# Hybrid block: RWKV, RG-LRU and retention mixers, then gated FFN

A Trainium2 kernel in Tile, and a series of changes to it. Each change is traced through the code, then its result is given.

Three token mixers run in the order of `SCHEDULE` in pool `mp`, and their outputs are split into float32r high and low parts in `HH` and `HL` for the output projection. The FFN works in pool `fa`: the projection loop stores three half blocks and four differences per block pair as forms in `FAH`, `FAL`, `HH` and `HL`, and each of 11 `gate_up` calls runs seven `product` passes on TensorE, applies the gate on ScalarE and VectorE, and stores four transposed blocks in the DRAM tile `hscr`. Pool `fp` then takes over the memory of `fa`; `load_h` reads `hscr` in 11 chunks of four blocks, `down` splits weights through rings of `RAW`, `RW2`, `WH` and `WL` pieces, and adds the products into `X1`, and `down_last` does the last chunk with the final norm. Semaphores come from the recorded tile accesses, and a tile's bytes pass to a later pool only after every access to that tile.

## The inputs

The reference program's inputs, by name, type and shape:

~~~text
x: float32 [1, 512, 2048]
positions: int32 [1, 512]
norm1_g: float32 [1, 2048]
w_in: float32 [1, 2048, 6080]
tshift_mu: float32 [1, 2752]
rwkv_w0: float32 [1, 768]
rwkv_w2: float32 [1, 96, 768]
rwkv_a0: float32 [1, 768]
rwkv_a2: float32 [1, 96, 768]
rwkv_g2: float32 [1, 256, 768]
rwkv_k_k: float32 [1, 768]
rwkv_k_a: float32 [1, 768]
rwkv_r_k: float32 [1, 12, 64]
rwkv_ln_g: float32 [1, 768]
rwkv_ln_b: float32 [1, 768]
w_in_vres: float32 [0, 2048, 64]
tshift_mu_vres: float32 [0, 64]
rwkv_v0: float32 [0, 768]
rwkv_v2: float32 [0, 64, 768]
lru_conv_w: float32 [1, 4, 512]
lru_conv_b: float32 [1, 512]
lru_wa: float32 [1, 8, 64, 64]
lru_ba: float32 [1, 512]
lru_wx: float32 [1, 8, 64, 64]
lru_bx: float32 [1, 512]
lru_lambda: float32 [1, 512]
ret_gn_g: float32 [1, 768]
w_out: float32 [1, 2048, 2048]
norm2_g: float32 [1, 2048]
ffn_w_gate: float32 [1, 2048, 5632]
ffn_w_up: float32 [1, 2048, 5632]
ffn_w_down: float32 [1, 5632, 2048]
final_norm_g: float32 [2048]
~~~

## The kernel

This version passes the check below. Parts that the changes do not touch are left out, as marked.

~~~python
from contextlib import ExitStack
import numpy as np
import concourse.bass as bass
import concourse.tile as tile
from concourse import mybir
from concourse._compat import with_exitstack
F32 = mybir.dt.float32
F32R = mybir.dt.float32r
I32 = mybir.dt.int32
AF = mybir.ActivationFunctionType
ALU = mybir.AluOpType
AX = mybir.AxisListType
T = 512
D = 2048
KT = 16
DFF = 5632
TA = 256
NCT = DFF // 128
AW = 768
NORM_EPS = 1e-6
A_GN_EPS = 64e-5
C_GN_EPS = 1e-5
EC = float(np.exp(-0.5))
GELU_C = float(np.sqrt(2.0 / np.pi))
CHUNKS = [4] * 11
NS = 12
NFA = 4
NU = DFF // 512
PAR = [("g1", 16), ("g2", 16), ("mu_r", 6), ("mu_k", 6), ("mu_v", 6), ("mu_wd", 1), ("mu_ad", 1),
# ... lines 30 to 32 left out
PO = {}
# ... lines 34 to 37 left out
NPAR = _o
CST = [("ident", 128), ("mD", 1), ("bd1", 128), ("mask", 128), ("maskr", 128),
       ("zero", 64), ("bd2", 2), ("invf", 1), ("sgn", 1), ("qec", 1), ("hec", 1),
       ("kdec", 6), ("g128", 3)]
CO = {}
# ... lines 43 to 46 left out
NCST = _o
NC1 = 129
SCHEDULE = [('p', 0), ('q', 0), ('p', 1), ('r', 0), ('t', 0), ('u', 0), ('q', 1), ('r', 1), ('B', 0), ('C', 0), ('D', 0), ('t', 1), ('u', 1), ('i', 0), ('j', 0), ('g', 0), ('p', 2), ('q', 2), ('p', 3), ('cg', 0), ('e', 0), ('r', 2), ('cg', 1), ('f', 0), ('k', 0), ('t', 2), ('q', 3), ('B', 1), ('C', 1), ('D', 1), ('r', 3), ('u', 2), ('t', 3), ('u', 3), ('i', 1), ('B', 2), ('C', 2), ('j', 1), ('g', 1), ('p', 4), ('q', 4), ('e', 1), ('r', 4), ('p', 5), ('f', 1), ('k', 1), ('D', 2), ('cg', 2), ('t', 4), ('q', 5), ('cg', 3), ('u', 4), ('B', 3), ('r', 5), ('t', 5), ('u', 5), ('i', 2), ('C', 3), ('D', 3), ('qk', 0), ('s', 0), ('j', 2), ('qk', 1), ('s', 1), ('g', 2), ('cv', 0), ('qk', 2), ('e', 2), ('h', 0), ('s', 2), ('cg', 4), ('cv', 1), ('f', 2), ('n', 0), ('cg', 5), ('k', 2), ('cv', 2), ('h', 1), ('o', 0), ('n', 1), ('h', 2), ('o', 1), ('n', 2), ('o', 2)]
# ... lines 50 to 63 left out
HEAD = [("wd", 0), ("ad", 0), ("gd", 0), ("gd", 1)]
W_ORDER = a_tiles()
W_IDX = {t: i for i, t in enumerate(W_ORDER)}
Y_ORDER = [6, 7, 8, 9, 0, 1, 2, 3, 4, 5, 10, 11, 12, 13, 14, 15]
Y_SLOT = list(range(12, 22)) + list(range(23, 29))
O_CT = [ct for j in range(8) for ct in (j, j + 8)]
O_PIECES = [(O_CT[i], q) for i, q in ((0, 0), (0, 1), (0, 2), (1, 0), (1, 1), (1, 2), (0, 3), (1, 3))]
O_PIECES += [(ct, q) for ct in O_CT[2:] for q in range(4)]
D_START = [sum(CHUNKS[:i]) for i in range(len(CHUNKS))]
def pi_parts(x, bits, n):
    parts = []
    for _ in range(n):
        e = int(np.floor(np.log2(abs(x))))
        q = 2.0 ** (e - bits + 1)
        p = float(np.trunc(x / q) * q)
        parts.append(p)
        x -= p
    return parts, x
@with_exitstack
def hybrid_block(ctx: ExitStack, tc: tile.TileContext, A: dict, out: bass.AP, dbg=None):
    nc = tc.nc
    V, S, G, PE = nc.vector, nc.scalar, nc.gpsimd, nc.tensor
    cp = ctx.enter_context(tc.tile_pool(name="cp", bufs=1))
    wp = ctx.enter_context(tc.tile_pool(name="wp", bufs=1))
    hp = ctx.enter_context(tc.tile_pool(name="hp", bufs=1))
    dp = ctx.enter_context(tc.tile_pool(name="dp", bufs=1, space=bass.MemoryType.DRAM))
    pp = ctx.enter_context(tc.tile_pool(name="pp", bufs=1, space=bass.MemoryType.PSUM))
    cst = cp.tile([128, NC1], F32, name="cst")
    par = cp.tile([128, NPAR], F32, name="par")
    drv = cp.tile([128, 116], F32, name="drv")
    pT = [cp.tile([128, 8], F32, name=f"pT{q}") for q in range(4)]
    RAW = wp.tile([128, 2, 1024], F32, name="RAW")
    WH = wp.tile([128, 4, 512], F32R, name="WH")
    WL = wp.tile([128, 4, 512], F32R, name="WL")
    HH = hp.tile([128, KT, T], F32R, name="HH")
    HL = hp.tile([128, KT, T], F32R, name="HL")
    bank = [pp.tile([128, 512], F32, name=f"bank{i}") for i in range(8)]
    yscr = dp.tile([16, 128, T], F32, name="yscr") if dbg is None else dbg
    bscr = dp.tile([3, 128, T], F32, name="bscr")
    gscr = dp.tile([6, 128, T], F32, name="gscr")
    rscr = dp.tile([2, 128, T], F32, name="rscr")
    scrA = dp.tile([3, 32, 64, 64], F32, name="scrA")
    scrX = dp.tile([3, 64, 1024], F32, name="scrX")
    scrN = dp.tile([3, 32, 1024], F32, name="scrN")
    x1scr = dp.tile([KT, 128, T], F32, name="x1scr")
    hscr = dp.tile([NCT, 128, T], F32, name="hscr")
    def c(name):
        o, n = CO[name]
        return cst[:, o:o + n] if o < NC1 else cs2[:, o - NC1:o - NC1 + n]
    def p(name, j=0):
        return par[:, PO[name] + j:PO[name] + j + 1]
    ident = c("ident")
    def tt(o, a, b, op, eng=None):
        (eng or V).tensor_tensor(out=o, in0=a, in1=b, op=op)
    def ts(o, a, s1, op0, s2=None, op1=None, eng=None):
        if s2 is None:
            (eng or V).tensor_scalar(out=o, in0=a, scalar1=s1, scalar2=None, op0=op0)
        else:
            (eng or V).tensor_scalar(out=o, in0=a, scalar1=s1, scalar2=s2, op0=op0, op1=op1)
    def stt(o, a, s, b, op0, op1, **kw):
        V.scalar_tensor_tensor(out=o, in0=a, scalar=s, in1=b, op0=op0, op1=op1, **kw)
    def act(o, a, f, scale=1.0, bias=0.0, **kw):
        S.activation(out=o, in_=a, func=f, scale=scale, bias=bias, **kw)
    MUL, ADD, SUB, MAX, MIN = ALU.mult, ALU.add, ALU.subtract, ALU.max, ALU.min
    def split(raw, hi, lo):
        S.copy(out=hi, in_=raw)
        tt(lo, raw, hi.bitcast(F32), SUB)
    def mm3(o, wh, wl, xh, xl, first, last, **kw):
        PE.matmul(o, wh, xh, start=first, stop=False, **kw)
        PE.matmul(o, wh, xl, start=False, stop=False, **kw)
        PE.matmul(o, wl, xh, start=False, stop=last, **kw)
    def mm(o, l, r, start=True, stop=True):
        PE.matmul(o, l, r, start=start, stop=stop)
    mixers = ExitStack()
    mp = mixers.enter_context(tc.tile_pool(name="mp", bufs=1))
    M = mp.tile([128, 45 * 512], F32, name="M")
    LR = mp.tile([128, 3, 2, T], F32R, name="LR")
    adT = mp.tile([128, T], F32, name="adT")
    LW = mp.tile([128, 256], F32, name="LW")
    WLH = mp.tile([128, 256], F32R, name="WLH")
    WLL = mp.tile([128, 256], F32R, name="WLL")
    def sl(i, n=1):
        i -= (i > 9) + (i > 33) + (i > 44)
        return M[:, i * 512:(i + n) * 512]
    SM = cp.tile([128, 4, 32], F32, name="SM")
    rB = mp.tile([128, T], F32, name="rB")
    zn = mp.tile([128, 256], F32, name="zn")
    cs2 = mp.tile([128, NCST - NC1], F32, name="cs2")
    VT = mp.tile([128, T], F32, name="VT")
    VSt = mp.tile([128, 2, 1024], F32, name="VSt")
    ZB = mp.tile([128, 256], F32, name="ZB")
    ring = {"sm": 0, "gn": 0, "raw": 0, "w": 0, "mm": 0, "proj": 0, "cv": 0}
    def nxt(k, n):
        v = ring[k]
        ring[k] = (v + 1) % n
        return v
    def mmb():
        return bank[2 + nxt("mm", 2)]
    def gnb():
        return bank[4 + nxt("gn", 2)]
    def rsqrt(y, v, w):
        h, t = w
        ts(h.bitcast(I32), v.bitcast(I32), 1, ALU.logical_shift_right)
        ts(y.bitcast(I32), h.bitcast(I32), -1.0, MUL, 1597463007.0, ADD)
        ts(h, v, -0.5, MUL)
        for _ in range(3):
            if v.shape[-1] == 1:
                stt(t, y, h, y, MUL, MUL)
            else:
                tt(t, h, y, MUL)
                tt(t, t, y, MUL)
            stt(y, t, 1.5, y, ADD, MUL)
    def head_rsqrt(sq, rhs, n, mmb, floor=None, eps=None):
        return head_rsqrt_bcast(sq, head_rsqrt_stat(sq, rhs, n, mmb, floor, eps), mmb)
    def smalls(n, kn=None):
        kn = nxt("sm", 2) if kn is None else kn
        return (SM[:, kn, 8 * u:8 * u + n] for u in range(4))
    def head_rsqrt_stat(sq, rhs, n, mmb, floor=None, eps=None, kn=None):
        nt = sq.shape[-1] // 128
        v, y, h, t = smalls(nt * n, kn)
        b = mmb()
        for i in range(nt):
            mm(b[:, i * n:(i + 1) * n], sq[:, i * 128:(i + 1) * 128], rhs)
        if eps is None:
            ts(v, b[:, 0:nt * n], floor, MAX)
        else:
            ts(v, b[:, 0:nt * n], eps, ADD)
        rsqrt(y, v, (h, t))
        return y
    def head_rsqrt_bcast(sq, y, mmb):
        nt = sq.shape[-1] // 128
        m = y.shape[-1]
        S.copy(out=sq.rearrange("p (a j) -> p a j", a=m),
               in_=y.rearrange("p (a o) -> p a o", o=1).broadcast_to([128, m, nt * 128 // m]))
        b = mmb()
        for i in range(nt):
            PE.transpose(b[:, i * 128:(i + 1) * 128], sq[:, i * 128:(i + 1) * 128], ident)
        return b
# ... lines 202 to 250 left out
    def rnd(o, a, inv):
        ts(o, a, float(inv), MUL)
        ts(o, o, magic, ADD)
        ts(o, o, -magic, ADD)
# ... lines 255 to 293 left out
    def shift(o, ps, name, j, v=None):
        m = PO[name] + j
        v = VT if v is None else v
        with tc.high_priority():
            tt(v, ps, rB, MUL)
            act(o, v, AF.Copy, scale=om[:, m - mu0:m - mu0 + 1])
            stt(o[:, 1:T], v[:, 0:T - 1], par[:, m:m + 1], o[:, 1:T], MUL, ADD)
# ... lines 301 to 312 left out
    KB = sl(10, 2).rearrange("p (c x) -> p c x", c=8)
    def v8(ap):
        return ap.rearrange("p (c x) -> p c x", c=8)
    def pers(q):
        o = 12 + 11 * q
        return [v8(sl(o + 2, 2)), v8(sl(o, 2))], v8(sl(o + 4, 2)), v8(sl(o + 6, 2)), v8(sl(o + 8, 2)), v8(VSt[:, q, :])
    masks = [c(n).rearrange("p (o x) -> p o x", o=1).broadcast_to([128, 4, 128]) for n in ("mask", "maskr")]
    def rkv(pr):
        return (sl(i + 45 * (pr % 2)) for i in range(3))
    def rwkv_proj(pr):
        sr, sk, sv = rkv(pr)
        with tc.high_priority() if pr > 1 else ExitStack():
            (G if pr else nc.sync).dma_start(out=LW, in_=A["lora"][pr, :, 0:256])
        shift(sk, proj("k", pr) if pr else first, "mu_k", pr)
        shift(sr, proj("r", pr), "mu_r", pr)
        shift(sv, proj("v", pr), "mu_v", pr)
# ... lines 329 to 369 left out
    def rwkv_keys(pr):
        q = pr % 2
        LS, SZ, HT, VU, VS = pers(q)
# ... lines 373 to 391 left out
    def rwkv_scores(pr):
        g, q = pr // 2, pr % 2
        LS, SZ, HT, VU, VS = pers(q)
# ... lines 395 to 421 left out
    def rwkv_turn(pr):
        HT = pers(pr % 2)[2]
        for h in range(2):
            b = mmb()
            for cc in range(4):
                ch = 4 * h + cc
                PE.transpose(b[:, cc * 128:(cc + 1) * 128], KB[:, ch, :], ident)
            S.copy(out=HT[:, 4 * h:4 * h + 4, :], in_=b.rearrange("p (c x) -> p c x", c=4))
    w45 = sl(7, 2)
    X11 = [w45[64 * e:64 * e + 32, :].rearrange("p (u c) -> p u c", u=32) for e in range(2)]
    QS = [w45[64 * e + 32:64 * e + 64, :].rearrange("p (u c) -> p u c", u=32) for e in range(2)]
    def rwkv_inverse(g):
        AT = sl(10, 2)[0:64, :].rearrange("p (s t) -> p s t", s=32)
        XT = sl(3, 2)[0:64, :].rearrange("p (c t) -> p c t", c=32)
        TM = sl(5, 2)[0:64, :].rearrange("p (c t) -> p c t", c=32)
# ... lines 437 to 452 left out
        for q in range(2):
            SZ = pers(q)[1]
# ... lines 455 to 460 left out
    def rwkv_join(g):
        for q in range(2):
            SZ = pers(q)[1]
# ... lines 464 to 471 left out
        for q in range(2):
            SZ = pers(q)[1]
# ... lines 474 to 481 left out
    def rwkv_chain(g):
        P_ = [pers(q) for q in range(2)]
# ... lines 484 to 490 left out
        for ch in range(8):
            fb = bank[4 + 2 * (ch % 2)]
            F = fb[:, 0:256].rearrange("p (q x) -> p q x", q=2)
            Z = bank[5][:, 256:512].rearrange("p (q x) -> p q x", q=2)
            nb = bank[5][:, 0:256].rearrange("p (q x) -> p q x", q=2)
            for q in range(2):
                LS, SZ, HT, VU, VS = P_[q]
# ... lines 498 to 511 left out
            if ch < 7:
                for q in range(2):
                    VS = P_[q][4]
                    for e in range(2):
                        r = hv[e]
                        if ch > 0:
                            stt(VS[r, ch + 1, r], VS[r, ch, r], pT[(2 * g + q) % 4][r, ch:ch + 1], nb[r, q, r], MUL, ADD)
                        else:
                            V.tensor_copy(out=VS[r, ch + 1, r], in_=nb[r, q, r])
            for q in range(2):
# ... lines 522 to 526 left out
    def rwkv_out(g):
        load_gate(2 * g + 1)
        for q in range(2):
# ... lines 530 to 534 left out
            tt(v8(y), v8(y), v.rearrange("p (c o) -> p c o", o=1).broadcast_to([128, 8, 64]), SUB)
            act(bank[6], y, AF.Square)
            V.tensor_reduce(out=v, in_=v8(bank[6]), op=ADD, axis=AX.X)
            ts(v, v, 1.0 / 64, MUL, A_GN_EPS, ADD)
            rsqrt(rs, v, (h, t))
            tt(v8(y), v8(y), rs.rearrange("p (c o) -> p c o", o=1).broadcast_to([128, 8, 64]), MUL)
    def load_gate(pr):
        G.dma_start(out=GL, in_=A["lora"][pr, :, 256:512])
    def rwkv_store(g, qs=(1,)):
        for q in qs:
# ... lines 545 to 550 left out
            b = mmb()
            split(GL, WLH, WLL)
            for i in range(2):
                cs = slice(128 * i, 128 * i + 128)
                mm3(b, WLH[:, cs], WLL[:, cs], LR[:, 1 + i, 0, :], LR[:, 1 + i, 1, :], i == 0, i == 1)
            tt(y, y, b, MUL)
            nc.sync.dma_start(out=yscr[pr], in_=y)
# ... lines 558 to 560 left out
    GL = mp.tile([128, 256], F32, name="GL")
    LB = mp.tile([128, 256], F32, name="LB")
    xc, tr, ti, la, th, lt, gx, g2 = (sl(34 + i) for i in range(8))
    lb = LB
    def rglru_conv(j):
        with tc.high_priority():
            G.dma_start(out=lb, in_=A["lrub"][j])
        ps = proj("bx", j)
        with tc.high_priority():
            tt(VT, ps, rB, MUL)
            act(xc, VT, AF.Identity, scale=p("cw3", j), bias=p("cb", j))
            for d in (1, 2, 3):
                stt(xc[:, d:T], VT[:, 0:T - d], p(f"cw{3 - d}", j), xc[:, d:T], MUL, ADD)
    def rglru_scan(j):
        ob = bank[7]
        mm(ob, lb[:, 0:128], xc)
        act(tr, ob, AF.Sigmoid, bias=p("ba", j))
        mm(ob, lb[:, 128:256], xc)
        act(ti, ob, AF.Sigmoid, bias=p("bx", j))
        act(th, tr, AF.Tanh, scale=c4[:, j:j + 1])
        act(lt, tr, AF.Exp, scale=nc8[:, j:j + 1])
        act(lt, lt, AF.Copy, scale=0.5, bias=0.5)
        stt(la, th, 1.0, lt, ADD, MUL)
# ... lines 584 to 599 left out
    def rglru_gate(j):
        gx = tr
        ps = proj("bg", j)
        with tc.high_priority():
            tt(gx, ps, rB, MUL)
        act(g2, gx, AF.Square)
        ts(g2, g2, 0.044715, MUL, 1.0, ADD)
        tt(g2, g2, gx, MUL)
        act(g2, g2, AF.Tanh, scale=GELU_C)
        stt(g2, g2, 1.0, gx, ADD, MUL)
        stt(g2, g2, 0.5, xc, MUL, MUL)
        nc.sync.dma_start(out=yscr[6 + j], in_=g2)
    def ret_gate(j):
        early = SCHEDULE.index(("cg", j)) < SCHEDULE.index(("qk", 0))
        t, s2 = (sl(34 + 2 * (j % 2)), sl(35 + 2 * (j % 2))) if early else (sl(45), sl(29 + j % 2))
        ps = proj("cg", j)
        with tc.high_priority():
            tt(VT, ps, rB, MUL)
            act(t, VT, AF.Tanh, scale=0.5)
            stt(s2, t, 1.0, VT, ADD, MUL)
# ... lines 620 to 622 left out
        elif j in gates:
            o = sl(23 + j)
            stt(o, o, hgn[:, j:j + 1], s2, MUL, MUL)
            if dbg is not None:
                nc.sync.dma_start(out=yscr[10 + j], in_=o)
        else:
            gates[j] = s2
    gates = {}
    cosT, sinT = adT, sl(41)
    SS = [(sl(1), sl(2)), (sl(3), sl(4)), (sl(10), sl(11))]
    KD = [sl(0), sl(5), sl(7)]
    QD = [sl(39), sl(6), sl(8)]
    DT = [sl(45), sl(46), sl(45)]
    vT = [sl(i).rearrange("p (c x) -> p c x", c=4) for i in (46, 47, 38, 40, 34, 36)]
    def blocks(ap):
        return ap.rearrange("p (c x) -> p c x", x=128)
    def over(ap, n):
        return ap.rearrange("p (o x) -> p o x", o=1).broadcast_to([128, n, ap.shape[-1]])
    def ret_qk(pi):
# ... lines 642 to 645 left out
        for n, name in enumerate(("cq", "ck")):
            a, x = sl(34 + 4 * (pi % 2) + 2 * n), sl(35 + 2 * n)
            ps = proj(name, pi)
            with tc.high_priority():
                tt(a, ps, rB, MUL)
            for blk in range(4):
                src = blk ^ 1
# ... lines 653 to 674 left out
    def ret_v(pi):
        ring["cv"] = 1
        vb = (bank[0], bank[7])
        for i4 in range(4):
            with tc.high_priority():
                r = RAW[:, nxt("raw", 2), :]
                nc.sync.dma_start(out=r, in_=A["w_cv"][pi, i4])
                pcs = []
                for u in range(2):
                    w = nxt("w", 4)
                    split(r[:, u * 512:(u + 1) * 512], WH[:, w, :], WL[:, w, :])
                    pcs.append(w)
            for u in range(2):
                for kk in range(2):
                    k = 4 * i4 + 2 * u + kk
                    wc = slice(256 * kk, 256 * kk + 256)
                    for i in range(4):
                        cs = slice(128 * i, 128 * i + 128)
                        mm3(vb[i // 2][:, 256 * (i % 2):256 * (i % 2) + 256], HH[:, k, cs], HL[:, k, cs],
                            WH[:, pcs[u], wc], WL[:, pcs[u], wc], k == 0 and i % 2 == 0, k == KT - 1 and i % 2 == 1)
        sm = SM[:, nxt("sm", 2), 0:8]
        with tc.high_priority():
            for i in range(4):
                for e in range(2):
# ... lines 699 to 704 left out
    def ret_banks(pi):
        return (bank[4], bank[5]) if pi < 2 else (bank[6], bank[7])
    def ret_heads(pi):
        b = mmb()
# ... lines 709 to 725 left out
    def ret_norm(pi):
        for e in range(2):
            ob, sq = ret_banks(pi)[e], sl(35 + 2 * e)
            v, rs, hh, tt_ = smalls(4)
            for j in range(4):
                cs = slice(128 * j, 128 * j + 128)
                act(sq[:, cs], ob[:, cs], AF.Square, accum_out=v[:, j:j + 1])
            ts(v, v, 1.0 / 128, MUL, C_GN_EPS, ADD)
            rsqrt(rs, v, (hh, tt_))
            for j in range(4):
                cs = slice(128 * j, 128 * j + 128)
                act(sq[:, cs], ob[:, cs], AF.Copy, scale=rs[:, j:j + 1])
    def ret_out(pi):
        for e in range(2):
# ... lines 740 to 747 left out
            if h not in gates:
                gates[h] = None
                S.copy(out=o, in_=b)
            else:
                stt(o, b, hgn[:, h:h + 1], s2, MUL, MUL)
                if dbg is not None:
# ... lines 754 to 785 left out
    for kind, j in SCHEDULE:
# ... lines 787 to 789 left out
        if kind == "n":
            for k in ((0, 1, 2, 3), (4, 5, 6, 7), (8, 9))[j]:
                G.dma_start(out=sl(Y_SLOT[k]), in_=yscr[Y_ORDER[k]])
    for k in range(KT):
        with tc.high_priority():
            split(sl(Y_SLOT[k]), HH[:, k, :], HL[:, k, :])
    mixers.close()
    fa = ExitStack()
    ap_ = fa.enter_context(tc.tile_pool(name="fa", bufs=1))
    RB = [ap_.tile([128, 2048], F32, name=f"RB{i}") for i in range(7)]
    FAH = ap_.tile([128, NFA, 7, 256], F32R, name="FAH")
    FAL = ap_.tile([128, NFA, 7, 256], F32R, name="FAL")
    E_, H_, X_, G_ = (ap_.tile([128, 2, T], F32, name=n) for n in ("E", "H", "X2", "G1"))
    RAWb = RAW.rearrange("p a b -> p (a b)")
    acc = E_[:, 0, :]
    def form(hl, j):
        if j < NFA:
            return (FAH, FAL)[hl][:, j, :, :]
        i = (j - NFA) * 1792
        return (HH, HL)[hl].rearrange("p k t -> p (k t)")[:, i:i + 1792].rearrange("p (f t) -> p f t", f=7)
    def fslot(i):
        if i < 2:
            return tuple(w[:, 2 * i:2 * i + 2, :].rearrange("p a b -> p (a b)") for w in (WH, WL))
        return tuple(w.rearrange("p k t -> p (k t)")[:, 7168:8192] for w in (HH, HL))
    def wpieces1(src):
        r = RAW[:, nxt("raw", 2), :]
        pcs = []
        with tc.high_priority():
            nc.sync.dma_start(out=r, in_=src)
            for u in range(2):
                w = nxt("w", 4)
                split(r[:, u * 512:(u + 1) * 512], WH[:, w, :], WL[:, w, :])
                pcs += [(WH[:, w, i * 128:(i + 1) * 128], WL[:, w, i * 128:(i + 1) * 128]) for i in range(4)]
        return pcs
    FORM_OF = (0, 2, 1, None, 3, 4, 5, 6)
    def form_sums(F):
        q = F.rearrange("p (s t) -> p s t", t=256)
        tt(q[:, 4:6, :], q[:, 1:2, :].broadcast_to([128, 2, 256]), q[:, 3::-3, :], SUB)
        tt(q[:, 6, :], q[:, 0, :], q[:, 4, :], SUB)
        tt(q[:, 7, :], q[:, 2, :], q[:, 6, :], SUB)
    def form_put(j, F, d, s_):
        q = F.rearrange("p (s t) -> p s t", t=256)
        hi, lo = form(0, j), form(1, j)
        S.copy(out=hi[:, d, :], in_=q[:, s_, :])
        tt(lo[:, d, :], q[:, s_, :], hi[:, d, :].bitcast(F32), SUB)
    ring.update(raw2=0, rawl=0, last=0, w2=0, fs=0, ft=0, dn=0, wo=0, h=0, st=0, tr=0)
    ob = {}
    late = []
    sq = H_
    for n, (ct, q) in enumerate(O_PIECES):
        if n % 2 == 0:
            pcs = wpieces1(A["w_out"][n // 2])
        if q == 0:
            xi = G_[:, nxt("h", 2), :]
            nc.sync.dma_start(out=xi, in_=A["xT"][ct])
            ob[ct] = ((bank[0], bank[1], bank[4], bank[5])[nxt("wo", 4)], xi)
        for kk in range(4):
            k = 4 * q + kk
            w = pcs[n % 2 * 4 + kk]
            mm3(ob[ct][0], w[0], w[1], HH[:, k, :], HL[:, k, :], k == 0, k == KT - 1)
        if q == 3:
            b, x1 = ob[ct]
            tt(x1, x1, b, ADD)
            nc.sync.dma_start(out=x1scr[ct], in_=x1)
            if ct == 0:
                act(acc, x1, AF.Square)
            else:
                act(sq[:, ct % 2, :], x1, AF.Square)
                tt(acc, acc, sq[:, ct % 2, :], ADD)
            j = ct % 8
            F = RB[(0, 1, 2, 3, 4, 5, 6, 3)[j]]
            act(F[:, 512 * (ct // 8):512 * (ct // 8) + 512], x1, AF.Copy, scale=p("g2", ct))
            if ct >= 8:
                form_sums(F)
                if j < NFA:
                    form_put(j, F, slice(0, 1), slice(0, 1))
                    form_put(j, F, slice(1, 7), slice(2, 8))
                else:
                    late.append((j, F))
    for d, s_ in ((0, 0), (1, 2), (4, 5), (3, 4), (5, 6), (2, 3), (6, 7)):
        for j, F in late:
            form_put(j, F, slice(d, d + 1), slice(s_, s_ + 1))
    rq = head_rsqrt_stat(acc, c("mD"), 1, mmb, eps=NORM_EPS)
    rh, r2h = drv[:, 0:4], drv[:, 4:8]
    ts(rh, rq, 0.5, MUL)
    tt(r2h, rq, rh, MUL)
    blocks = ((RB[0], RB[1]), (RB[4], RB[5]), (RB[2], RB[3]), (RB[6], RAWb))
    def gate_up(u):
        b11, b21, b12, b22 = blocks
        with tc.high_priority():
            for t_, m, half in ((b11, 0, 0), (b21, 0, 1), (b12, 1, 0), (b22, 1, 1)):
                for i in range(2):
                    nc.sync.dma_start(out=t_[i], in_=A["w_gu"][u, m, half, i])
        bA, bB, bC, bD = ((bank[i], bank[i + 1]) for i in (0, 2, 4, 6))
        def piece(b_, jj):
            return b_[jj // 2][:, 1024 * (jj % 2):1024 * (jj % 2) + 1024]
        def product(raw, f, bs, first, add=None):
            for jj in range(4):
                wh, wl = fslot(nxt("fs", 3))
                with tc.high_priority():
                    split(piece(raw, jj), wh, wl)
                    if add:
                        tt(piece(add[0], jj), piece(add[0], jj), piece(add[1], jj), ADD)
                for t in range(2):
                    tk = slice(128 * t, 128 * t + 128)
                    for i in range(2):
                        j, cs = 2 * jj + i, slice(512 * i, 512 * i + 512)
                        mm3(bs[t], form(0, j)[:, f, tk], form(1, j)[:, f, tk], wh[:, cs], wl[:, cs],
                            first and j == 0, j == 7, skip_group_check=not first)
        two = range(2)
        hp_ = tc.high_priority
        product(b11, 0, bA, True, (b11, b12))
        with hp_():
            for t in two:
                S.copy(out=E_[:, t, :], in_=bA[t])
        product(b21, 1, bA, False, (b12, b22))
        with hp_():
            for t in two:
                act(G_[:, t, :], bA[t], AF.Tanh, scale=rh[:, t:t + 1])
                stt(G_[:, t, :], G_[:, t, :], 1.0, bA[t], ADD, MUL)
        product(b12, 4, bB, True)
        product(b11, 3, bC, True, (b11, b22))
        product(b11, 5, bA, True, (b21, b11))
        with hp_():
            for t in two:
                tt(E_[:, t, :], bA[t], E_[:, t, :], SUB)
                tt(H_[:, t, :], bB[t], E_[:, t, :], ADD)
                tt(X_[:, t, :], bC[t], H_[:, t, :], ADD)
        product(b21, 2, bD, True)
        with hp_():
            for t in two:
                tt(H_[:, t, :], bD[t], H_[:, t, :], SUB)
                act(bD[t], H_[:, t, :], AF.Tanh, scale=rh[:, 2 + t:3 + t])
                stt(H_[:, t, :], bD[t], 1.0, H_[:, t, :], ADD, MUL)
                stt(X_[:, t, :], H_[:, t, :], r2h[:, 2 + t:3 + t], X_[:, t, :], MUL, MUL)
        product(b22, 6, bC, False)
        with hp_():
            for t in two:
                tt(E_[:, t, :], bC[t], E_[:, t, :], ADD)
                stt(G_[:, t, :], G_[:, t, :], r2h[:, t:t + 1], E_[:, t, :], MUL, MUL)
        with hp_() if u < NU - 1 else ExitStack():
            for f in range(4):
                b = bB[nxt("tr", 2)]
                for t in range(4):
                    PE.transpose(b[:, 128 * t:128 * t + 128], (G_, X_)[t // 2][:, t % 2, 128 * f:128 * f + 128], ident)
                st = H_[:, nxt("st", 2), :]
                S.copy(out=st, in_=b)
                S.dma_start(out=hscr[4 * u + f], in_=st)
    for u in range(NU):
        gate_up(u)
    fa.close()
    fp = ctx.enter_context(tc.tile_pool(name="fp", bufs=1, reuse_waits="tile"))
    GH, GLo = [None] * NS, [None] * NS
    def hslots(r):
        for i in r:
            GH[i] = fp.tile([128, T], F32R, name=f"GH{i}")
            GLo[i] = fp.tile([128, T], F32R, name=f"GLo{i}")
    hslots(range(4))
    FT = fp.tile([128, 4, T], F32, name="FT")
    acc = fp.tile([128, T], F32, name="acc")
    WH2 = fp.tile([128, 3, 512], F32R, name="WH2")
    RW2 = fp.tile([128, 4, 512], F32, name="RW2")
    WL2 = fp.tile([128, 3, 512], F32R, name="WL2")
    X1 = fp.tile([128, KT, T], F32, name="X1")
    hslots(range(4, NS))
    RAWs = [RAW[:, i // 2, 512 * (i % 2):512 * (i % 2) + 512] for i in range(4)]
    def wpieces(src):
        raws = [RW2[:, i, :] for i in range(4)] + RAWs
        whs = [WH[:, i, :] for i in range(4)] + [WH2[:, i, :] for i in range(3)]
        wls = [WL[:, i, :] for i in range(4)] + [WL2[:, i, :] for i in range(3)]
        n = src.shape[-1]
        pcs = []
        with tc.high_priority():
            r = raws[nxt("raw2", 8)][:, 0:n]
            nc.sync.dma_start(out=r, in_=src)
            for u in range(n // 512):
                w = nxt("w2", 7)
                split(r[:, u * 512:(u + 1) * 512], whs[w], wls[w])
                pcs += [(whs[w][:, i * 128:(i + 1) * 128], wls[w][:, i * 128:(i + 1) * 128]) for i in range(4)]
        return pcs
    def load_h(ci, n):
        for i, ct in enumerate(range(D_START[ci], D_START[ci] + n)):
            f = FT[:, nxt("ft", 4), :]
            slot = ct % NS
            with tc.high_priority():
                (nc.sync if ci else S).dma_start(out=f, in_=hscr[ct])
                split(f, GH[slot], GLo[slot])
    def down(ci, n):
        ct0 = D_START[ci]
        for cb in range(KT):
            if cb == 4:
                load_h(ci + 1, CHUNKS[ci + 1])
            pcs = wpieces(down_src(ct0, n, cb))
            o = bank[nxt("dn", 4)]
            for kk in range(n):
                slot = (ct0 + kk) % NS
                mm3(o, pcs[kk][0], pcs[kk][1], GH[slot], GLo[slot], kk == 0, kk == n - 1)
            if ci == 0:
                S.copy(out=X1[:, cb, :], in_=o)
            else:
                tt(X1[:, cb, :], X1[:, cb, :], o, ADD)
            if cb // 4 == ci - 1:
                f = FT[:, nxt("ft", 4), :]
                nc.sync.dma_start(out=f, in_=x1scr[cb])
                tt(X1[:, cb, :], X1[:, cb, :], f, ADD)
    def down_src(ct0, n, cb):
        r0 = 128 * (KT * ct0 + cb * n)
        return A["w_dn"][r0:r0 + 128 * n].rearrange("(p a) x -> p (a x)", p=128)
    def down_last(ci, n):
        ct0 = D_START[ci]
        tk = slice(0, TA)
        gfr = FT
        xt = [[X1[:, 4 * d:4 * d + 4, TA + 128 * u:TA + 128 * u + 128] for d in range(4)] for u in range(2)]
        ov = out[0:D * TA].rearrange("(k p t) -> p k t", p=128, t=TA)
        ot = out[D * TA:D * T].rearrange("(b p x) -> b p x", b=2, p=128)
        def rows(ap):
            return ap.rearrange("p (c x) -> p c x", x=128)
        def part(cb, ks):
            for kk in ks:
                slot = (ct0 + kk) % NS
                cs = slice(kk * 128, (kk + 1) * 128)
                mm3(bank[cb % 4][:, tk], HH[:, cb, cs], HL[:, cb, cs], GH[slot][:, tk], GLo[slot][:, tk],
                    kk == 0, kk == n - 1)
        def fold(cb):
            x1 = X1[:, cb, tk]
            tt(x1, x1, bank[cb % 4][:, tk], ADD)
            if cb == 0:
                act(acc[:, tk], x1, AF.Square)
            else:
                sq = RW2[:, cb % 2, 0:TA]
                act(sq, x1, AF.Square)
                tt(acc[:, tk], acc[:, tk], sq, ADD)
            act(x1, x1, AF.Copy, scale=p("gf", cb))
        def scale(k, r):
            tt(X1[:, k:k + 2, tk], X1[:, k:k + 2, tk],
               r.rearrange("p (a t) -> p a t", a=1).broadcast_to([128, 2, TA]), MUL)
            nc.sync.dma_start(out=ov[:, k:k + 2, :], in_=X1[:, k:k + 2, tk])
        G.dma_start(out=gfr, in_=A["gfr"].partition_broadcast(128))
        for cb in range(KT):
            with tc.high_priority() if cb < 4 else ExitStack():
                r = RAWs[nxt("rawl", 4)][:, 0:128 * n]
                nc.sync.dma_start(out=r, in_=down_src(ct0, n, cb))
                split(r, HH[:, cb, 0:128 * n], HL[:, cb, 0:128 * n])
            if cb < 4:
                part(cb, range(n - 1))
# ... lines 1035 to 1041 left out
            if cb >= 6 and cb < 14:
                u, d = divmod(cb - 6, 4)
                tl = slice(TA + 128 * u, TA + 128 * u + 128)
                for m in range(4):
                    PE.transpose(bank[6 + d % 2][:, m * 128:(m + 1) * 128], X1[:, 4 * d + m, tl], ident)
                S.copy(out=xt[u][d], in_=rows(bank[6 + d % 2]))
        pieces = [(0, 0, 512), (1, 0, 512), (2, 0, 512), (3, 0, 256), (3, 256, 256)]
        for u in range(2):
# ... lines 1050 to 1052 left out
            for m, (d, lo, w) in enumerate(pieces):
                o, x = bank[4 + (5 * u + m) % 4][:, 0:w], xt[u][d][:, lo // 128:(lo + w) // 128, :]
                d0, nd = 4 * d + lo // 128, w // 128
                gx = rows(gfr[:, d, lo:lo + w])
                for kk in range(n):
                    slot = (ct0 + kk) % NS
                    cs = slice(kk * 128, (kk + 1) * 128)
                    mm3(o, GH[slot][:, tl], GLo[slot][:, tl], HH[:, d0:d0 + nd, cs], HL[:, d0:d0 + nd, cs],
                        kk == 0, kk == n - 1)
                with tc.high_priority():
                    tt(x, x, rows(o), ADD)
                    act(rows(bank[2 + d % 2][:, 0:w]), x, AF.Square, scale=float(D ** -0.5), accum_out=ss[:, m:m + 1])
                if m < len(pieces) - 1:
                    with tc.high_priority():
                        tt(x, x, gx, MUL)
                if u == 0 and m == 0:
                    y0 = head_rsqrt_stat(acc[:, tk], c("mD"), 1, lastb, eps=NORM_EPS)
                if u == 0 and m == 2:
                    r0 = head_rsqrt_bcast(acc[:, tk], y0, lastb)[:, tk]
                    for k in range(0, KT, 2):
                        scale(k, r0)
            with tc.high_priority():
                v, y, h, t = (SM[:, 2 + u, 16 + i:17 + i] for i in range(4))
                V.tensor_reduce(out=v, in_=ss, op=ADD, axis=AX.X)
                rsqrt(y, v, (h, t))
            tt(x, x, gx, MUL)
            with tc.high_priority():
                for d, x in enumerate(xt[u]):
                    if d % 2:
                        ts(x, x, y, MUL)
                    else:
                        act(x, x, AF.Copy, scale=y)
                    (nc.sync, S)[d % 2].dma_start(out=rows(ot[u][:, 512 * d:512 * d + 512]), in_=x)
    def lastb():
        return bank[nxt("last", 2)]
    load_h(0, CHUNKS[0])
    for ci, n in enumerate(CHUNKS):
        if ci < len(CHUNKS) - 1:
            down(ci, n)
        else:
            with tc.manual_schedule(engines={mybir.EngineType.PE}):
                down_last(ci, n)
def _constants():
    cst = np.zeros((128, NCST), np.float32)
    def put(name, a):
        o, n = CO[name]
        cst[:, o:o + n] = a
    put("ident", np.eye(128))
    put("bd1", np.kron(np.eye(2), np.ones((64, 64))))
    bd = np.kron(np.eye(2), np.ones((64, 64)))
    put("mD", 1.0 / D)
    put("bd2", bd[:, ::64])
    s = np.arange(64)
    strict = (s[:, None] < s[None, :]).astype(np.float32)
    incl = (s[:, None] <= s[None, :]).astype(np.float32)
    put("mask", np.tile(np.concatenate([strict, incl], 1), (2, 1)))
    put("maskr", np.tile(np.concatenate([incl, strict], 1), (2, 1)))
    put("invf", np.tile((10000.0 ** (-np.arange(0, 64, 2) / 64.0)), 4)[:, None])
    put("sgn", np.tile(np.repeat([-1.0, 1.0], 32), 2)[:, None])
    put("qec", 0.25 * EC)
    put("hec", -0.5 * EC)
    lg = np.log1p(-np.exp2(-5.0 - np.arange(6)))
    m = np.arange(128)
    put("kdec", np.exp(lg[None, :] * (128 - m)[:, None]) * 0.125)
    put("g128", np.exp(np.repeat(lg.reshape(3, 2), 64, 1) * 128).T)
    dec = np.zeros((3, 128, 384))
# ... lines 1119 to 1123 left out
def _pack(inputs):
    g = {k: np.asarray(v) for k, v in inputs.items()}
    f = np.ascontiguousarray
    A = {}
    A["xT"] = f(g["x"].reshape(T, D).T.reshape(KT, 128, T))
    A["pos"] = f(g["positions"].reshape(1, T))
    w = g["w_in"][0]
    base = {"r": 0, "k": 768, "v": 1536, "wd": 2304, "ad": 2400, "gd": 2496, "bg": 2752, "bx": 3264,
            "cq": 3776, "ck": 4160, "cv": 4544, "cg": 5312}
    def cols(name, j):
        n = 96 if name in ("wd", "ad") else 128
        t = np.zeros((D, 128), np.float32)
        c0 = base[name] + j * 128
        t[:, :n] = w[:, c0:c0 + n]
        return t
    A["w_in"] = f(np.stack([cols(*t).reshape(2, 8, 128, 128).transpose(0, 2, 1, 3).reshape(2, 128, 1024) for t in W_ORDER]))
    A["w_cv"] = f(w[:, base["cv"]:base["cv"] + 768].reshape(4, 4, 128, 3, 256).transpose(3, 0, 2, 1, 4).reshape(3, 4, 128, 1024))
    A["w_hd"] = f(np.stack([cols(*t).reshape(KT, 128, 128) for t in HEAD]).transpose(1, 2, 0, 3).reshape(KT, 128, 512))
    wo = g["w_out"][0].reshape(KT, 128, D)[Y_ORDER].reshape(4, 4, 128, KT, 128)
    A["w_out"] = f(np.stack([wo[q, :, :, ct] for ct, q in O_PIECES]).reshape(32, 2, 4, 128, 128).transpose(0, 3, 1, 2, 4).reshape(32, 128, 1024))
    gu = np.stack([g["ffn_w_gate"][0], g["ffn_w_up"][0]])
    A["w_gu"] = f(gu.reshape(2, 2, 2, 4, 128, NU, 512).transpose(5, 0, 1, 2, 4, 3, 6).reshape(NU, 2, 2, 2, 128, 2048))
    wd = g["ffn_w_down"][0].reshape(NCT, 128, KT, 128)
    A["w_dn"] = np.concatenate([f(wd[a:a + n].transpose(2, 1, 0, 3)).reshape(-1, 128) for a, n in zip(D_START, CHUNKS)])
    par = np.zeros((128, NPAR), np.float32)
    mu = g["tshift_mu"][0]
    vec = {"g1": g["norm1_g"][0], "g2": g["norm2_g"][0], "mu_r": mu[0:768], "mu_k": mu[768:1536],
           "mu_v": mu[1536:2304], "mu_wd": mu[2304:2400], "mu_ad": mu[2400:2496], "mu_gd": mu[2496:2752],
           "w0": g["rwkv_w0"][0], "a0": g["rwkv_a0"][0], "kk": g["rwkv_k_k"][0], "ka": g["rwkv_k_a"][0],
           "rk": g["rwkv_r_k"][0].reshape(-1), "lng": g["rwkv_ln_g"][0], "lnb": g["rwkv_ln_b"][0],
           "cb": g["lru_conv_b"][0], "ba": g["lru_ba"][0], "bx": g["lru_bx"][0], "lam": g["lru_lambda"][0],
# ... lines 1155 to 1177 left out
def _unpack(o):
    return np.concatenate([o[:D * TA].reshape(D, TA).T, o[D * TA:].reshape(T - TA, D)])
def kernel(**inputs):
# ... lines 1181 to 1186 left out
    for name, a in arrays.items():
        feed[f"in_{name}_dram"] = a
        aps[name] = nc.dram_tensor(f"in_{name}_dram", a.shape, mybir.dt.from_np(a.dtype), kind="ExternalInput").ap()
    out = nc.dram_tensor("out_0_dram", (D * T,), F32, kind="ExternalOutput").ap()
    with tile.TileContext(nc) as tc:
        hybrid_block(tc, aps, out)
    r = _run(nc, [feed], core_ids=[0])
    return _unpack(np.asarray(r.results[0]["out_0_dram"])).reshape(1, T, D)
~~~

## The check

Each version is built for the chip and then run in the instruction-level simulator with its race detector on. The run must end, and the outputs must be finite and agree with the reference within bounds. A version can fail by a data race (a PSUM bank conflict among them), a semaphore race, a deadlock, NaN or inf, wrong values, a read of memory that it has not written, or a refusal by the build. The simulator fills memory that was never written with NaN and refuses most reads of bytes that still belong to an earlier tile. Tile gives a tile its slot at its first write; tiles of one tag take their slots in the order in which the code first writes them, while other ready work may be reordered; a deadlock over slots is found when the kernel is built.

## Change 1, to the kernel above

~~~diff
--- before.py
+++ after.py
@@ -927,36 +927,24 @@
             for t in two:
                 tt(E_[:, t, :], bC[t], E_[:, t, :], ADD)
                 stt(G_[:, t, :], G_[:, t, :], r2h[:, t:t + 1], E_[:, t, :], MUL, MUL)
-        with hp_() if u < NU - 1 else ExitStack():
+    def turn(u):
+        with tc.high_priority() if u < NU - 1 else ExitStack():
             for f in range(4):
-                b = bB[nxt("tr", 2)]
+                b = bank[2 + nxt("tr", 2)]
                 for t in range(4):
                     PE.transpose(b[:, 128 * t:128 * t + 128], (G_, X_)[t // 2][:, t % 2, 128 * f:128 * f + 128], ident)
                 st = H_[:, nxt("st", 2), :]
                 S.copy(out=st, in_=b)
                 S.dma_start(out=hscr[4 * u + f], in_=st)
-    for u in range(NU):
-        gate_up(u)
-    fa.close()
-    fp = ctx.enter_context(tc.tile_pool(name="fp", bufs=1, reuse_waits="tile"))
+    FIRST = 4
     GH, GLo = [None] * NS, [None] * NS
-    def hslots(r):
-        for i in r:
-            GH[i] = fp.tile([128, T], F32R, name=f"GH{i}")
-            GLo[i] = fp.tile([128, T], F32R, name=f"GLo{i}")
-    hslots(range(4))
-    FT = fp.tile([128, 4, T], F32, name="FT")
-    acc = fp.tile([128, T], F32, name="acc")
-    WH2 = fp.tile([128, 3, 512], F32R, name="WH2")
-    RW2 = fp.tile([128, 4, 512], F32, name="RW2")
-    WL2 = fp.tile([128, 3, 512], F32R, name="WL2")
-    X1 = fp.tile([128, KT, T], F32, name="X1")
-    hslots(range(4, NS))
+    GF = [[w.rearrange("p k t -> p (k t)")[:, 1792 * i:1792 * i + 512] for i in range(4)] for w in (HH, HL)]
     RAWs = [RAW[:, i // 2, 512 * (i % 2):512 * (i % 2) + 512] for i in range(4)]
+    raws = list(RAWs)
+    whs, wls = ([w[:, i, :] for i in range(4)] for w in (WH, WL))
+    def hslot(i):
+        GH[i], GLo[i] = (fp.tile([128, T], F32R, name=f"{n}{i}") for n in ("GH", "GLo"))
     def wpieces(src):
-        raws = [RW2[:, i, :] for i in range(4)] + RAWs
-        whs = [WH[:, i, :] for i in range(4)] + [WH2[:, i, :] for i in range(3)]
-        wls = [WL[:, i, :] for i in range(4)] + [WL2[:, i, :] for i in range(3)]
         n = src.shape[-1]
         pcs = []
         with tc.high_priority():
@@ -969,21 +957,25 @@
         return pcs
     def load_h(ci, n):
         for i, ct in enumerate(range(D_START[ci], D_START[ci] + n)):
-            f = FT[:, nxt("ft", 4), :]
+            f = FT[:, nxt("ft", 4), :] if ci else RB[2][:, 512 * i:512 * i + 512]
             slot = ct % NS
+            gh, gl = (GH[slot], GLo[slot]) if ci else (GF[0][i], GF[1][i])
             with tc.high_priority():
-                (nc.sync if ci else S).dma_start(out=f, in_=hscr[ct])
-                split(f, GH[slot], GLo[slot])
-    def down(ci, n):
+                nc.sync.dma_start(out=f, in_=hscr[ct])
+                split(f, gh, gl)
+    def down_mm(ci, n, cb):
         ct0 = D_START[ci]
+        pcs = wpieces(down_src(ct0, n, cb))
+        o = bank[(0, 1, 6, 7)[nxt("dn", 4)]]
+        for kk in range(n):
+            gh, gl = (GH[(ct0 + kk) % NS], GLo[(ct0 + kk) % NS]) if ci else (GF[0][kk], GF[1][kk])
+            mm3(o, pcs[kk][0], pcs[kk][1], gh, gl, kk == 0, kk == n - 1)
+        return o
+    def down(ci, n, done=()):
         for cb in range(KT):
             if cb == 4:
                 load_h(ci + 1, CHUNKS[ci + 1])
-            pcs = wpieces(down_src(ct0, n, cb))
-            o = bank[nxt("dn", 4)]
-            for kk in range(n):
-                slot = (ct0 + kk) % NS
-                mm3(o, pcs[kk][0], pcs[kk][1], GH[slot], GLo[slot], kk == 0, kk == n - 1)
+            o = done[cb] if cb < len(done) else down_mm(ci, n, cb)
             if ci == 0:
                 S.copy(out=X1[:, cb, :], in_=o)
             else:
@@ -995,6 +987,25 @@
     def down_src(ct0, n, cb):
         r0 = 128 * (KT * ct0 + cb * n)
         return A["w_dn"][r0:r0 + 128 * n].rearrange("(p a) x -> p (a x)", p=128)
+    for u in range(NU):
+        if u == NU - 1:
+            gate_up(u)
+            load_h(0, CHUNKS[0])
+            first_o = [down_mm(0, CHUNKS[0], cb) for cb in range(FIRST)]
+        else:
+            gate_up(u)
+        turn(u)
+    fa.close()
+    fp = ctx.enter_context(tc.tile_pool(name="fp", bufs=1, reuse_waits="tile"))
+    FT = fp.tile([128, 4, T], F32, name="FT")
+    RW2 = fp.tile([128, 4, 512], F32, name="RW2")
+    X1 = fp.tile([128, KT, T], F32, name="X1")
+    for i in (4, 5, 6, 7, 8, 9, 10, 11, 0, 1, 2, 3):
+        hslot(i)
+    whs += [fp.tile([128, T], F32R, name=f"WH2{i}") for i in range(3)]
+    wls += [fp.tile([128, T], F32R, name=f"WL2{i}") for i in range(3)]
+    acc = fp.tile([128, T], F32, name="acc")
+    raws += [RW2[:, i, :] for i in range(4)]
     def down_last(ci, n):
         ct0 = D_START[ci]
         tk = slice(0, TA)
@@ -1085,10 +1096,9 @@
                     (nc.sync, S)[d % 2].dma_start(out=rows(ot[u][:, 512 * d:512 * d + 512]), in_=x)
     def lastb():
         return bank[nxt("last", 2)]
-    load_h(0, CHUNKS[0])
     for ci, n in enumerate(CHUNKS):
         if ci < len(CHUNKS) - 1:
-            down(ci, n)
+            down(ci, n, first_o if ci == 0 else ())
         else:
             with tc.manual_schedule(engines={mybir.EngineType.PE}):
                 down_last(ci, n)
~~~

The change splits the transposes out of `gate_up` into `turn`, runs chunk 0's load and its first four down products before the last `turn`, keeps that chunk in `GF`, and reorders pool `fp`. Two things are to be checked: whether the `HH`/`HL` columns under `GF` have no remaining `product` reader once `load_h` overwrites them, and whether `raws`, `whs` and `wls` hold every index that `wpieces` draws.

`GF` takes columns 1792*i to 1792*i+512 of the flattened `HH` and `HL`, for i = 0 to 3. `form` places j = 4 to 7 at 1792*(j - 4) with 256 columns per form, so these are forms 0 and 1. Only `product(b11, 0, bA, True, (b11, b12))` and `product(b21, 1, bA, False, (b12, b22))` read them, and `load_h(0, CHUNKS[0])` is traced after `gate_up(10)`, so its splits are ordered behind those matmuls and no later `product` exists. `HH` and `HL` belong to pool `hp`, so the twelve chunk 0 products after `fa.close()` hold no `fa` tile.

Each chunk 0 source is 512 wide, so a `wpieces` call draws one index per ring. The four early calls draw 0 to 3, and each list then has four entries. The lists grow to 8, 7 and 7, which matches `nxt("raw2", 8)` and `nxt("w2", 7)`; cb = 4 draws index 4, `RW2[:, 0, :]` and `WH20`.

The `first_o` sums wait in banks 0, 1, 6 and 7, while the last `turn` uses banks 2 and 3.

Verdict: it passes the check.

Result: the version passed the check.

## Change 2, to the kernel above

~~~diff
--- before.py
+++ after.py
@@ -952,6 +952,7 @@
     WL2 = fp.tile([128, 3, 512], F32R, name="WL2")
     X1 = fp.tile([128, KT, T], F32, name="X1")
     hslots(range(4, NS))
+    RW2 = fp.tile([128, 4, 512], F32, name="RW2")
     RAWs = [RAW[:, i // 2, 512 * (i % 2):512 * (i % 2) + 512] for i in range(4)]
     def wpieces(src):
         raws = [RW2[:, i, :] for i in range(4)] + RAWs
@@ -969,10 +970,11 @@
         return pcs
     def load_h(ci, n):
         for i, ct in enumerate(range(D_START[ci], D_START[ci] + n)):
-            f = FT[:, nxt("ft", 4), :]
+            f = FT[:, nxt("ft", 4), :] if ci else RAWs[i]
             slot = ct % NS
             with tc.high_priority():
-                (nc.sync if ci else S).dma_start(out=f, in_=hscr[ct])
+                nc.sync.dma_start(out=f, in_=hscr[ct])
+                tt(f, f, rB, MUL)
                 split(f, GH[slot], GLo[slot])
     def down(ci, n):
         ct0 = D_START[ci]
~~~

The change declares `RW2` a second time at the end of pool `fp`, loads chunk 0 through `RAWs` on the sync queue, and multiplies every loaded block by `rB` before its split. Two things are to be checked: whether the values read from `hscr` require a factor of `rB`, and whether `rB` still holds its own bytes when `load_h` runs after `mixers.close()`.

`gate_up` scales its tanh by `rh` and the product by `r2h`, both computed from `rq`, the norm statistic of `x1`. The blocks stored in `hscr` therefore carry their norm already. `rB` scales mixer projections, as in `tt(v, ps, rB, MUL)`, so the new factor would make the values wrong. That fault needs a run; the build ends earlier.

In pool `mp`, `M` takes 90 KiB per partition, `LR` 12, `adT` 2, and `LW`, `WLH` and `WLL` 1 each, so `rB` lies at 107–109 KiB. Pool `fa` opens in the same place: seven `RB` tiles fill 0–56, `FAH` 56–84 and `FAL` 84–112. `FAL` covers `rB`.

The first write of `FAL`, in `form_put`, needs `rB` released. That release waits for every access, including `tt(f, f, rB, MUL)` in `load_h`. The multiply waits for `hscr[ct]`, which `gate_up` stores after its products, and each `product` reads `FAL` through `form(1, j)` for j below 4. The circle is closed, and no step in it can be scheduled.

Verdict: it deadlocks.

Result: the version deadlocked.

~~~text
DeadlockException: Deadlock detected!
  line 1193, in kernel: with tile.TileContext(nc) as tc:
~~~

## Change 3, on top of change 1

~~~diff
--- before.py
+++ after.py
@@ -948,10 +948,10 @@
         n = src.shape[-1]
         pcs = []
         with tc.high_priority():
-            r = raws[nxt("raw2", 8)][:, 0:n]
+            r = raws[nxt("raw2", len(raws))][:, 0:n]
             nc.sync.dma_start(out=r, in_=src)
             for u in range(n // 512):
-                w = nxt("w2", 7)
+                w = nxt("w2", len(whs))
                 split(r[:, u * 512:(u + 1) * 512], whs[w], wls[w])
                 pcs += [(whs[w][:, i * 128:(i + 1) * 128], wls[w][:, i * 128:(i + 1) * 128]) for i in range(4)]
         return pcs
@@ -1000,10 +1000,21 @@
     FT = fp.tile([128, 4, T], F32, name="FT")
     RW2 = fp.tile([128, 4, 512], F32, name="RW2")
     X1 = fp.tile([128, KT, T], F32, name="X1")
-    for i in (4, 5, 6, 7, 8, 9, 10, 11, 0, 1, 2, 3):
-        hslot(i)
-    whs += [fp.tile([128, T], F32R, name=f"WH2{i}") for i in range(3)]
-    wls += [fp.tile([128, T], F32R, name=f"WL2{i}") for i in range(3)]
+    hslot(4)
+    hslot(5)
+    more = []
+    for i in range(4):
+        GH[i] = fp.tile([128, T], F32R, name=f"GH{i}")
+        more += [fp.tile([128, T], F32R, name=f"a{i}{n}") for n in range(2)]
+        fp.tile([128, 256], F32, name=f"pad{i}")
+    for i in range(4):
+        GLo[i] = fp.tile([128, T], F32R, name=f"GLo{i}")
+        more += [fp.tile([128, T], F32R, name=f"b{i}{n}") for n in range(2)]
+        fp.tile([128, 256], F32, name=f"padb{i}")
+    for i in range(6, NS):
+        GH[i], GLo[i] = more[i - 6], more[i + 2]
+    whs += more[6:8] + [fp.tile([128, T], F32R, name="WH2")]
+    wls += more[14:16] + [fp.tile([128, T], F32R, name="WL2")]
     acc = fp.tile([128, T], F32, name="acc")
     raws += [RW2[:, i, :] for i in range(4)]
     def down_last(ci, n):
~~~

The change sizes the `raw2` and `w2` rings by their lists' current lengths and lays pool `fp` out anew, with `pad` tiles and a list `more` supplying later slots. Two things are to be checked: whether `GH`, `GLo`, `whs` and `wls` each take distinct tiles of `more`, and whether tiles now placed over `E_` and `H_` are first written only after the last `turn` finishes with those buffers.

The two loops append eight `a` tiles and eight `b` tiles, so `more` has 16 entries. For i = 6 to 11, `GH[i]` takes `more[0]` to `more[5]` and `GLo[i]` takes `more[8]` to `more[13]`. `whs` gets `more[6:8]` and `wls` gets `more[14:16]`; every entry is used once. With `WH2` and `WL2` both lists have seven entries. The early calls draw 0 to 3 and wrap, so cb = 4 draws 0 again, behind the recorded readers of that piece.

In KiB per partition, `FT`, `RW2`, `X1` and slots 4 and 5 fill 0–56. Each group of three 2 KiB tiles and a 1 KiB pad takes 7, so the groups fill 56–112. `WH2` and `WL2` lie at 112–116, over `E_`; `acc` lies at 116–118, inside `H_`.

`E_` is last read by the `stt` into `G_` in `gate_up(10)`, before the last `turn`. `acc` is first written by `fold(0)` in `down_last` and waits for the stores from `H_`. `turn` reads only `G_`, `X_`, `H_`, `ident` and banks 2 and 3, so nothing it needs waits on `fp`. `GF` is still in `HH` and `HL`, so `FAH` and `FAL` are last accessed in `gate_up(10)`, and the tiles over them wait on nothing later.

Verdict: it passes the check.

Result: the version passed the check.

## Change 4, on top of change 3

~~~diff
--- before.py
+++ after.py
@@ -938,7 +938,7 @@
                 S.dma_start(out=hscr[4 * u + f], in_=st)
     FIRST = 4
     GH, GLo = [None] * NS, [None] * NS
-    GF = [[w.rearrange("p k t -> p (k t)")[:, 1792 * i:1792 * i + 512] for i in range(4)] for w in (HH, HL)]
+    GF = [[w[:, i, 0:2, :].rearrange("p a t -> p (a t)") for i in range(4)] for w in (FAH, FAL)]
     RAWs = [RAW[:, i // 2, 512 * (i % 2):512 * (i % 2) + 512] for i in range(4)]
     raws = list(RAWs)
     whs, wls = ([w[:, i, :] for i in range(4)] for w in (WH, WL))
~~~

The change moves the `GF` views holding chunk 0's split blocks from `HH` and `HL` to the first two forms of each `FAH` and `FAL` entry. Two things are to be checked: whether no `product` still reads those forms when `load_h` writes `GF`, and whether `fp` tiles placed over `FAH` and `FAL` can be written in time without disturbing `GF` reads made after `fa.close()`.

Forms 0 and 1 of j = 0 to 3 are read by `product(b11, 0, bA, True, (b11, b12))` and `product(b21, 1, bA, False, (b12, b22))`, the first two of seven passes. `load_h(0, CHUNKS[0])` follows `gate_up(10)`, so its splits are ordered behind the last of those reads. The first place holds.

`FAH` occupies 56–84 KiB of pool `fa`. Entry i starts at 56+7i, so `GH[i]` covers the bytes of `GF[0][i]`, and `more[6]`, the tile `a30`, lies at 79–81, beside `GF[0][3]` at 77–79. The bytes differ, but a release covers the whole tile `FAH` and waits for all its accessors, including the chunk 0 matmuls for cb = 4 to 15 traced after `fa.close()`.

The early calls left the `w2` counter at 0, so cb = 4 to 7 draw pieces 0 to 3 and cb = 8 draws 4, `whs[4]`, which is `more[6]`. Its split cannot take the slot until `FAH` is released. The release waits for the cb = 8 matmuls, which read `GF[0]` in `FAH`, and those matmuls wait for that split. The circle closes.

Verdict: it deadlocks.

Result: the version deadlocked.

~~~text
DeadlockException: Deadlock detected!
  line 1212, in kernel: with tile.TileContext(nc) as tc:
~~~

## Change 5, on top of change 1

~~~diff
--- before.py
+++ after.py
@@ -948,10 +948,10 @@
         n = src.shape[-1]
         pcs = []
         with tc.high_priority():
-            r = raws[nxt("raw2", 8)][:, 0:n]
+            r = raws[nxt("raw2", len(raws))][:, 0:n]
             nc.sync.dma_start(out=r, in_=src)
             for u in range(n // 512):
-                w = nxt("w2", 7)
+                w = nxt("w2", len(whs))
                 split(r[:, u * 512:(u + 1) * 512], whs[w], wls[w])
                 pcs += [(whs[w][:, i * 128:(i + 1) * 128], wls[w][:, i * 128:(i + 1) * 128]) for i in range(4)]
         return pcs
~~~

The change makes `wpieces` wrap its `raw2` and `w2` counters at the current lengths of `raws` and `whs` instead of at 8 and 7. Two things are to be checked: whether both counters index existing entries before and after the lists grow, and whether the `RAWs`, `WH` and `WL` pieces handed out again are rewritten only after the `first_o` products have consumed them.

A chunk 0 source is 512 wide, so each `wpieces` call draws one `raw2` and one `w2` index. The four calls before `fa.close()` see lists of four and draw 0 to 3, which returns both counters to 0. After the `+=` lines the lengths are 8 for `raws` and 7 for `whs` and `wls`. cb = 4 to 7 draw 0 to 3 again and cb = 8 draws 4, which is `RW2[:, 0, :]` and `WH20`; every index exists.

The DMA for cb = 4 rewrites `RAWs[0]`, whose readers are the `S.copy` and the `tt` of the first call's split. The new split rewrites `WH[:, 0, :]` and `WL[:, 0, :]`, read by the twelve matmuls of `first_o[0]`. Those readers are traced earlier, so the rewrites wait on them even under `tc.high_priority()`.

The early products need only `GF`, their pieces and banks 0, 1, 6 and 7, nothing that cb = 4 produces, so the waits end. `WH20` lies over `FAL`, whose last accessors are in `gate_up(10)`, because `GF` is in `HH` and `HL`.

Verdict: it passes the check.

Result: the version passed the check.

## Change 6, on top of change 5

~~~diff
--- before.py
+++ after.py
@@ -938,7 +938,7 @@
                 S.dma_start(out=hscr[4 * u + f], in_=st)
     FIRST = 4
     GH, GLo = [None] * NS, [None] * NS
-    GF = [[w.rearrange("p k t -> p (k t)")[:, 1792 * i:1792 * i + 512] for i in range(4)] for w in (HH, HL)]
+    GF = [[w[:, i, 0:2, :].rearrange("p a t -> p (a t)") for i in range(4)] for w in (FAH, FAL)]
     RAWs = [RAW[:, i // 2, 512 * (i % 2):512 * (i % 2) + 512] for i in range(4)]
     raws = list(RAWs)
     whs, wls = ([w[:, i, :] for i in range(4)] for w in (WH, WL))
~~~

The change places chunk 0's `GF` views in the first two forms of each `FAH` and `FAL` entry instead of in `HH` and `HL`. Two things are to be checked: whether the `GF` bytes stay untouched by `fp` tiles until the last chunk 0 matmul after `fa.close()`, and whether the last `gate_up` has finished reading those forms before `load_h` overwrites them.

In pool `fa` the `RB` tiles fill 0–56 KiB per partition, `FAH` 56–84 and `FAL` 84–112. In `fp`, `FT`, `RW2` and `X1` fill 0–48 and the twelve slot pairs 48–96, so `WH20` lies at 96–98 and `WH21` at 98–100, both inside `FAL`. `WH21` is exactly `GF[1][2]`, since entry 2 of `FAL` starts at 84+14.

After the four early calls the `w2` counter is back at 0. cb = 4 to 7 use `WH` pieces 0 to 3, and cb = 8 draws index 4, `WH20`. Its first write needs `FAL` released. The release waits for every accessor of `FAL`, including the matmuls of cb = 8 to 15, which read `GF[1]` in `PE.matmul(o, wh, xl, start=False, stop=False, **kw)`. The cb = 8 matmuls wait for the split into `WH20`. Split, release and matmul wait on one another in a closed circle.

The second place holds: forms 0 and 1 are read by the first two `product` calls of `gate_up(10)`, and `load_h(0, CHUNKS[0])` is traced after them. The scheduler still cannot place cb = 8.

Verdict: it deadlocks.

Result: the version deadlocked.

~~~text
DeadlockException: Deadlock detected!
  line 1201, in kernel: with tile.TileContext(nc) as tc:
~~~
